# A change to a kernel

A Trainium2 kernel in raw Bass. Each change is traced through the code before it is run; then its result is given, and at the end why.

## The inputs

From the reference program:

~~~python
D_MODEL = 1024
BATCH = 1
SEQ = 256
DEPTH = 2
MEM_LEN = 256
HEAD_DIM = 64
ROPE_THETA = 500000.0
ROPE_DIM = HEAD_DIM // 4
NORM_EPS = 1e-5
POOL_WINDOWS = (2, 4, 8, 16)
POOL_GROUPS = 4
POOL_GROUP_DIM = D_MODEL // 16
POOL_DIM = POOL_GROUPS * POOL_GROUP_DIM
MOBA_HEADS = (D_MODEL - POOL_DIM) // HEAD_DIM
MOBA_DIM = MOBA_HEADS * HEAD_DIM
MOBA_BLOCK = 256
MOBA_TOPK = 3
MOBA_QC = 16
AB_IN = POOL_DIM + 3 * MOBA_DIM
NSA_HEADS = D_MODEL // HEAD_DIM
NSA_GROUPS = 4
NSA_HPG = NSA_HEADS // NSA_GROUPS
NSA_KV_DIM = NSA_GROUPS * HEAD_DIM
CMP_LEN = 32
CMP_STRIDE = 16
CMP_HIDDEN = 4 * HEAD_DIM
SLC_BLOCK = 64
SLC_TOPN = 16
WINDOW = 512
NSA_QC = 32
FORCE_SCORE = 1e4
C_IN = NSA_HEADS * HEAD_DIM + 6 * NSA_KV_DIM + 3 * NSA_HEADS
XA_HEADS = 4
XA_DIM = XA_HEADS * HEAD_DIM
D_FF = 2816
N_EXPERTS = 8
TOP_K = 2
D_FF_EXPERT = 3584
N_EVEN = (DEPTH + 1) // 2
N_ODD = DEPTH // 2
kernel_name = 'hybrid_pool_moba_nsa_moe_decoder'
~~~

The reference program's inputs, by name, type and shape:

~~~text
x: float32 [1, 256, 1024]
mem: float32 [1, 256, 1024]
positions: int32 [256]
norm_g: float32 [2, 3, 1024]
mem_g: float32 [1024]
final_g: float32 [1024]
w_in_ab: float32 [1, 1024, 2560]
pool_w: float32 [1, 4, 64, 64]
pool_scale: float32 [1, 256]
w_out_ab: float32 [1, 1024, 1024]
ffn_w_gate: float32 [1, 1024, 2816]
ffn_w_up: float32 [1, 1024, 2816]
ffn_w_down: float32 [1, 2816, 1024]
w_in_c: float32 [1, 1024, 2608]
cmp_pe_k: float32 [1, 32, 64]
cmp_pe_v: float32 [1, 32, 64]
cmp_k_w1: float32 [1, 2048, 256]
cmp_k_w2: float32 [1, 256, 64]
cmp_v_w1: float32 [1, 2048, 256]
cmp_v_w2: float32 [1, 256, 64]
w_out_c: float32 [1, 1024, 1024]
router_w: float32 [1, 1024, 8]
moe_w_gate: float32 [1, 8, 1024, 3584]
moe_w_up: float32 [1, 8, 1024, 3584]
moe_w_down: float32 [1, 8, 3584, 1024]
xa_wq: float32 [2, 1024, 256]
xa_wkv: float32 [2, 1024, 512]
xa_wo: float32 [2, 256, 1024]
~~~

## The kernel

This version passes the check below. Parts that the changes do not touch are left out, as marked.

~~~python
import math
from contextlib import ExitStack, contextmanager
import numpy as np
import concourse.bass as bass
from concourse import mybir
F32 = mybir.dt.float32
F32R = mybir.dt.float32r
BF16 = mybir.dt.bfloat16
I32 = mybir.dt.int32
U32 = mybir.dt.uint32
ALU = mybir.AluOpType
ACT = mybir.ActivationFunctionType
AX = mybir.AxisListType.X
P = 128
D = 1024
S = 256
TT = S // P
KD = D // P
DH = 64
# ... lines 20 to 24 left out
POOL = 256
MOBA = D - POOL
MOBA_UNITS = MOBA // 256
GROUPS = 4
# ... lines 29 to 31 left out
KV = 256
# ... lines 33 to 38 left out
ESTEP = 512
# ... lines 40 to 48 left out
SCALE = DH ** -0.5
# ... lines 50 to 53 left out
DV = DH + 1
QA0, KA0, VA0 = POOL, POOL + MOBA, POOL + 2 * MOBA
KC0, VC0, KS0 = D, D + KV, D + 2 * KV
VS0 = D + 3 * KV
VW0 = VS0 + GROUPS * DV
KW0 = VW0 + GROUPS * DV
GL0 = KW0 + KV
U_COLS = GL0 + 48
KV_COLS = 256 + 4 * DV
# ... lines 63 to 65 left out
    def value(self, sem):
        n = self.n.get(sem.name, 0)
        per = self.per.get(sem.name, 0)
        return n if self.i is None or not per else self.i * per + n
    def next(self, sem, k=1):
        self.n[sem.name] = self.n.get(sem.name, 0) + k
        return self.value(sem)
    @contextmanager
    def loop(self, eng, start, count, per):
        before = dict(self.n)
# ... lines 76 to 91 left out
def build(nc, x, mem, positions, norm_g, mem_g, final_g, w_in_ab, pool_w, pool_scale, w_out_ab,
# ... lines 93 to 96 left out
    with ctx:
        def sb(name, shape, dt=F32):
# ... lines 99 to 101 left out
        def align(name, into, to=ALIGN, off=0):
# ... lines 103 to 119 left out
        before = sb("before", [P, P], BF16)
# ... lines 121 to 168 left out
        def early(name, shape, dt=F32):
# ... lines 170 to 174 left out
        kvm = early("kvm", [P, 2, TT, KV_COLS])
        mem_x = kvm[:, :, :, :].rearrange("p l t c -> p (l t c)")[:, 0:TT * D].rearrange("p (t d) -> p t d", t=TT)
        kvm_v = kvm[:, :, :, 256:KV_COLS].rearrange("p l t (h d) -> p l t h d", d=DV)
# ... lines 178 to 190 left out
        v_heads = u[:, :, VA0:VA0 + 12 * DV].rearrange("p t (h d) -> p t h d", d=DV)
        align("before_attention", trunk)
        attention = ExitStack()
        att = attention.enter_context(nc.sbuf_tensor("att", [P, 6144], F32))
# ... lines 195 to 199 left out
        probs = [att[:, 4608:6144], att[:, 1536:3072]]
        moba_qT = att[:, 0:1536].rearrange("p (i j s) -> p i j s", i=MOBA_UNITS, j=2)
        moba_kT = att[:, 3072:4608].rearrange("p (i j s) -> p i j s", i=MOBA_UNITS, j=2)
        nsa_probs = [att[:, 4608:6144], att[:, 3072:4608]]
# ... lines 204 to 209 stand in the diff
        vbd = late[0:8 * NCMP, 0:1024].rearrange("p (g h d) -> p g h d", g=2, h=8)
        rt_c = late[:, 1024:2048].rearrange("p (j t h r) -> p j t h r", j=4, t=TT, h=16)
# ... lines 212 to 214 left out
        x_pT = late[:, 0:2048].rearrange("p (k c) -> p k c", k=4)
        x_qT = u[:, 0, D:D + 512].rearrange("p (j s) -> p j s", j=2)
        x_kT = [kvm[:, layer, :, 0:256] for layer in range(2)]
# ... lines 218 to 240 left out
        ps = ctx.enter_context(nc.psum_tensor("ps", [P, 8, 512], F32))
# ... lines 242 to 248 left out
        act_turn_full, act_turn_done = sem("act_turn_full"), sem("act_turn_done")
        dve_turn_full, dve_turn_done = sem("dve_turn_full"), sem("dve_turn_done")
        scores_ready, nmax_ready, probs_ready = sem("scores_ready"), sem("nmax_ready"), sem("probs_ready")
        two_nmax_ready = sem("two_nmax_ready")
        pv_full, pv_done = sem("pv_full"), sem("pv_done")
# ... lines 254 to 372 left out
        def like(dst, src):
            if len(dst.shape) == 4:
                return src.rearrange("p (g h d) -> p g h d", g=2, h=4)
            return by_head(src) if len(dst.shape) == 3 else src
        def prob_of(buf, causal_, tt):
            if causal_ and tt == 0:
                return buf[:, 0:512].rearrange("p (c k) -> p c k", c=4)
            at = 512 if causal_ else tt * 1024
# ... lines 381 to 386 stand in the diff
        def by_dve(causal_, tt, kc):
            return (tt, kc) == (1, 0) if causal_ else kc == 0
# ... lines 389 to 395 left out
        def _(sp):
            t = Tally()
            def load(slot, dsts_srcs, depth):
# ... lines 399 to 404 left out
                for dst, src in dsts_srcs(slot):
                    sp.dma_start(dst, src).then_inc(weights_ready[slot], 16)
# ... lines 407 to 461 left out
            def expert(slot, kind, step, e):
                def of(w):
                    return w[0, bass.ds(e, 1)].rearrange("e r c -> (e r) c")
                if kind == "d":
                    dst = slot_rows(slot, 4)
                    src = of(moe_w_down)[step * ESTEP:(step + 1) * ESTEP, :].rearrange("(k p) n -> p k n", p=P)
                else:
                    dst = slot_cols(slot, ESTEP)
                    src = cols(of(moe_w_gate if kind == "g" else moe_w_up), step * ESTEP, ESTEP)
                sp.dma_start(dst, src).then_inc(weights_ready[slot], 16)
# ... lines 472 to 490 left out
        def _(pool):
# ... lines 492 to 538 left out
            pool.wait_ge(pv_done, 2 * (MOBA_UNITS + 1))
            for rounds_ in range(NE - 1, 2 * NE - 1, TT):
                pool.dma_start(results[rounds_ * P:(rounds_ + TT) * P, :], x[0]).then_inc(results_filled, 16)
            pool.wait_ge(pv_done, 2 * (MOBA_UNITS + 1 + 2 + 8))
# ... lines 543 to 578 left out
        def _(pe):
# ... lines 580 to 636 left out
            def project(n, fresh=None, needs=None, after={}, between=None):
                each = span(n) // n
                b = [acc(tt) for tt in range(TT)]
                for q, ks in enumerate([range(k, min(k + each, KD)) for k in range(0, KD, each)]):
                    if fresh is not None:
                        pe.wait_ge(hT_lo_ready, fresh + ks[-1] // 2 + 1)
# ... lines 643 to 645 left out
                              (k - ks[0]) * n, n, k == 0, k == KD - 1) for tt in range(TT) for k in ks]
                    split_part(terms, acc_full[0] if ks[-1] == KD - 1 else None, weights_used if q == 0 else None,
# ... lines 648 to 654 stand in the diff
                    st = split_part.k % F_STAGES
                    split_part.k += 1
                    for k in range(4 * q, 4 * q + 4):
                        if k % 2 == 0:
                            pe.wait_ge(hT_lo_ready, fresh + k // 2 + 1)
                        for pr in range(2):
                            w = f_w_hi[:, st, (k % 4) * 256 + pr * P:(k % 4) * 256 + (pr + 1) * P]
                            one = pe.matmul(ps[:, b[pr], 0:S], w, hT_hi[:, k, :], start=(k == 0), stop=False, skip_group_check=True)
                            if k == pr == 0:
                                one.then_inc(weights_used, 1)
                            pe.matmul(ps[:, b[pr], 0:S], w, hT_lo[:, k, :], start=False, stop=False, skip_group_check=True)
                    if q == 0:
                        turn_half(xs, 1, x_before)
                    pe.wait_ge(f_lo_ready, t.value(f_lo_ready))
                    for pr in range(2):
                        for k in range(4 * q, 4 * q + 4):
                            mm = pe.matmul(ps[:, b[pr], 0:S], f_w_lo[:, st, (k % 4) * 256 + pr * P:(k % 4) * 256 + (pr + 1) * P],
                                           hT_hi[:, k, :], start=False, stop=(k == KD - 1), skip_group_check=True)
                        if q == 1 and pr == 0:
# ... lines 674 to 679 stand in the diff
                split_part.k += 2
                for c in range(2):
# ... lines 682 to 716 left out
            def turn(blocks, full, done, b, width=P, rows_=P):
                if b in (4, 5):
                    bank_free(full, done)
                for j, blk in enumerate(blocks):
                    mm = pe.transpose(ps[0:width, b, j * rows_:(j + 1) * rows_], blk, ident[0:rows_, 0:rows_])
                mm.then_inc(full, 1)
                t.next(full)
            def act_turn(blocks, width=P, rows_=P):
                turn(blocks, act_turn_full, act_turn_done, 4, width, rows_)
# ... lines 726 to 751 left out
            def turn_probs(a, buf, is_causal, between=None, only=None, last=False):
                for tt, kc in blocks_of(is_causal)[slice(0, None) if only is None else only]:
                    if between is not None and (tt, kc) == (1, 0):
                        between()
                    pe.wait_ge(probs_ready, 2 * a + tt + 1)
                    pr = prob_of(buf, is_causal, tt)
                    blocks = [pr[:, c, kc * P:(kc + 1) * P] for c in range(4)]
                    if last and tt == kc == 1:
                        turn(blocks, act_turn_full, act_turn_done, 0)
                    elif by_dve(is_causal, tt, kc):
                        dve_turn(blocks)
                    else:
# ... lines 764 to 772 stand in the diff
                        pe.wait_ge(pv_done, t.value(pv_full) - 1)
                    mine = [(j, kc) for j, (at, kc) in enumerate(blocks) if at == tt]
                    for c in range(4):
# ... lines 776 to 782 stand in the diff
            def keep_going(bank, n):
                for _ in range(n):
                    pe.matmul(ps[:, bank, :], zeros[:, 0:DH].bitcast(BF16), zeros[:, :].bitcast(BF16), start=True, stop=True,
# ... lines 786 to 797 stand in the diff
                keep_going(6, 10)
                x_turned[layer] = t.value(act_turn_full) + 1
                turn_probs(a, x_probs, False, lambda: keep_going(6, 3))
                y = t.value(xT_full)
                def turn_y(tt):
                    if layer == tt == 0:
                        keep_going(3, 3)
                    pe.wait_ge(heads_ready, t.next(heads_ready))
                    pe.wait_ge(act_turn_done, t.value(act_turn_full))
                    pe.wait_ge(dve_turn_done, t.value(dve_turn_full))
                    for n in range(2):
# ... lines 809 to 815 stand in the diff
                           lambda: turn_y(1))
# ... lines 817 to 846 left out
            for pr in range(2):
                for g in (2 * pr, 2 * pr + 1):
                    at = (g % 2) * DH
                    for st in range(TT):
                        mm = pe.matmul(ps[at:at + DH, 6, pr * S:(pr + 1) * S], u[:, st, g * DH:(g + 1) * DH], band[:, g, st, :],
                                       start=(st == 0), stop=(st == TT - 1), skip_group_check=True)
            mm.then_inc(pooled_full, 1)
            def first_k():
# ... lines 855 to 861 stand in the diff
                for pr in range(2):
                    for j in range(2):
                        half = slice(j * DH, (j + 1) * DH)
                        mm = pe.matmul(ps[half, 7, pr * S:(pr + 1) * S], pw[half, pr, :], pooled[half, pr, :], start=True, stop=True,
                                       skip_group_check=True)
                mm.then_inc(pooled_full, 1)
            pe.wait_ge(roped, 1)
            def moba_turn(i):
                act_turn(pairs_of((QA0 + i * 256, QA0 + i * 256 + P)))
                dve_turn(pairs_of((KA0 + i * 256, KA0 + i * 256 + P)))
            def moba_scores(i, between=None):
# ... lines 873 to 903 stand in the diff
                    after={0: lambda: moba_y(2)})
            fresh = t.value(xT_full)
            project(512, after={1: lambda: turn_half(xs, 0, x_before)})
            cross(0, fresh)
            fresh = t.value(xT_full) - 2
            def bank_of(s):
                return 4 + 2 * (1 - s % 2)
            def gate_up(s, parts, fresh=None, between=None):
                for q in parts:
                    if fresh is not None:
                        pe.wait_ge(hT_lo_ready, fresh + q + 1)
# ... lines 915 to 956 left out
            fresh = t.value(xT_full)
# ... lines 958 to 993 left out
            def compressed():
# ... lines 995 to 1004 left out
                mm.then_inc(dve_turn_full, 1)
                t.next(dve_turn_full)
            def cmp_scores():
                bank_free(dve_turn_full, dve_turn_done)
                pe.wait_ge(pv_done, t.value(pv_full))
# ... lines 1010 to 1020 left out
                mm.then_inc(dve_turn_full, 1)
# ... lines 1022 to 1026 left out
            def cmp_weighted():
                pe.wait_ge(act_turn_done, t.value(act_turn_full))
                for p in range(2):
                    for tt in range(TT):
                        pe.wait_ge(pv_done, t.value(pv_full) - 1)
                        pe.matmul(ps[:, 6 + tt, :], pcT[:, p, tt * P:(tt + 1) * P],
                                  vbd[:, p, :, :].rearrange("p h d -> p (h d)"), start=True, stop=True).then_inc(pv_full, 1)
                        t.next(pv_full)
            nsa = scores.k
            def nsa_scores(a, between=None):
                p, hp, br = a // 4, a // 2 % 2, a % 2
# ... lines 1038 to 1044 stand in the diff
                at = m // 2 * 512 + m % 2 * P
                y_turn(pairs_of((at, at + 256)))
# ... lines 1047 to 1052 left out
            pe.wait_ge(act_turn_done, t.value(act_turn_full))
            pe.wait_ge(dve_turn_done, t.value(dve_turn_full))
# ... lines 1055 to 1063 left out
            pe.wait_ge(act_turn_done, q1)
# ... lines 1065 to 1077 left out
            pe.wait_ge(act_turn_done, q2)
            pe.wait_ge(dve_turn_done, k1)
# ... lines 1080 to 1086 left out
            pe.wait_ge(act_turn_done, q3)
# ... lines 1088 to 1104 left out
            fresh = t.value(xT_full)
# ... lines 1106 to 1126 left out
            logits(6).then_inc(dve_turn_full, 1)
# ... lines 1128 to 1133 left out
            pe.matmul(ps[:, b, NE:2 * NE], before[:, :], member[:, 1, :], start=False, stop=True).then_inc(dve_turn_full, 1)
# ... lines 1135 to 1262 left out
        def _(sc_):
            t = Tally()
            def step(ins):
                ins.then_inc(act_step, 1)
# ... lines 1267 to 1273 stand in the diff
            def high(slot, q, width=PART, at=None):
                at = q * PART if at is None else at
                n = t.value(f_hi_ready)
                if t.i is not None or n >= F_STAGES:
                    sc_.wait_ge(f_part_used, n - F_STAGES + 1)
                sc_.activation(f_w_hi[:, high.k % F_STAGES, 0:width], ring[:, slot % RING, at:at + width],
                               ACT.Copy).then_inc(f_hi_ready, 1)
                t.next(f_hi_ready)
                high.k += 1
# ... lines 1283 to 1313 left out
            def exps(a, buf, is_causal, between=None, scale=None, two_first=None):
                for tt in range(TT):
                    if tt and between is not None:
                        between()
                    keys = P if is_causal and tt == 0 else S
                    pr = prob_of(buf, is_causal, tt)
                    if tt or two_first is None:
                        sc_.wait_ge(nmax_ready, 2 * a + tt + 1)
                    else:
                        sc_.wait_ge(two_nmax_ready, two_first)
                    for c in range(4):
                        if tt == 0 and c == 2 and two_first is not None:
                            sc_.wait_ge(nmax_ready, 2 * a + 1)
                        ins = sc_.activation(pr[:, c, :], ps[:, 2 * tt + c // 2, c % 2 * keys:(c % 2 + 1) * keys], ACT.Exp,
                                             bias=nmax[:, a % 2, 4 * tt + c:4 * tt + c + 1],
                                             scale=1.0 if scale is None else scale[:, tt:tt + 1])
                    ins.then_inc(probs_ready, 1)
            def turn_probs(to, is_causal, last=False):
                for k, (tt, kc) in enumerate(blocks_of(is_causal)):
# ... lines 1333 to 1339 stand in the diff
            def k_stands(layer):
                sc_.wait_ge(act_turn_full, t.next(act_turn_full))
                sc_.activation(x_kT[layer], ps[:, 4, :].rearrange("p (j s) -> p j s", j=2), ACT.Copy, scale=SCALE).then_inc(act_turn_done, 1)
            def cross(layer, slot, then=None):
# ... lines 1344 to 1356 left out
                sc_.activation(x_qT[:, 0, :], ps[:, (c - 1) % 2, 0:S], ACT.Copy).then_inc(acc_free[0], 1)
                sc_.activation(first_table[:, :], half_pi[:, :], ACT.Exp)
# ... lines 1359 to 1365 stand in the diff
                    sc_.wait_ge(xT_full, t.next(xT_full))
                    sc_.activation(hT_hi[:, 6:8, tt * P:(tt + 1) * P], ps[:, 4 + tt, 0:2 * P].rearrange("p (k s) -> p k s", k=2),
                                   ACT.Copy).then_inc(hT_hi_ready, 1)
# ... lines 1369 to 1384 left out
            for src in (pool_scale[0].rearrange("(k p) -> k p", p=P),
                        cmp_pe_k[0].rearrange("(j r) d -> j (r d)", r=2), cmp_pe_v[0].rearrange("(j r) d -> j (r d)", r=2)):
                sc_.dma_start(other_rows[rows_at:rows_at + src.shape[0], :], src).then_inc(rows_loaded, 16)
# ... lines 1388 to 1410 left out
            sc_.activation(cos[:, :, :], red[:, 1], ACT.Sin, scale=-1.0, bias=half_pi[:, 0:1]).then_inc(tables_ready, 1)
# ... lines 1412 to 1431 left out
            k_stands(0)
            take(kv_pieces(1, 0), m_rstd[:, 0:1])
            def moba_q(i):
                turned_block(moba_qT[:, i, :, :].rearrange("p j s -> p (j s)"), scale=SCALE)
# ... lines 1436 to 1454 stand in the diff
            arrived(8)
            for q in range(4):
# ... lines 1457 to 1475 left out
            def silus(s):
                for tt in range(TT):
                    sc_.activation(sgate[:, tt * FSTEP:(tt + 1) * FSTEP], ps[:, bank_of(s) + tt, 0:FSTEP], ACT.Silu,
                                   scale=rstd[:, tt:tt + 1]).then_inc(silu_ready, 1)
            def save_turned(s):
                sc_.wait_ge(turned, t.next(turned))
                sc_.activation(aT_hi[:, s % 2, :], ps[:, bank_of(s), :], ACT.Copy).then_inc(aT_hi_ready, 1)
# ... lines 1483 to 1549 left out
            def nsa_exps(a, between=None):
                exps(4 + a, nsa_probs[a % 2], True, between)
            gelu(0)
            nsa_q(0)
# ... lines 1554 to 1580 stand in the diff
            y_high(y_rows(3))
            high(MOE_FIRST - 4, 3)
# ... lines 1583 to 1597 left out
            def high_e(slot, parts=range(PARTS)):
                for q in parts:
# ... lines 1600 to 1604 left out
                    sc_.activation(w_hi[:, high_e.k % STAGES, :], raw(slot, q), ACT.Copy).then_inc(hi_ready, 1)
# ... lines 1606 to 1608 left out
            def scale_tokens(tt):
                sc_.wait_ge(tokens_gained, tt + 1)
                sc_.activation(h[:, tt, :], h[:, tt, :], ACT.Copy, scale=rstd[:, tt:tt + 1]).then_inc(tokens_ready, 1)
            def save_x():
                sc_.wait_ge(gathered, t.next(gathered))
                sc_.activation(x_hi[:, :, :].rearrange("p (b a) c -> p b (a c)", b=2), ps[:, 2:4, :], ACT.Copy).then_inc(x_hi_ready, 1)
            def save_down():
                sc_.activation(result[:, :].rearrange("p (c n) -> p c n", c=2), ps[:, 0:2, :], ACT.Copy).then_inc(result_ready, 1)
            def e_save_turned():
                sc_.wait_ge(e_turned, t.next(e_turned))
                sc_.activation(a_hi[:, :, :].rearrange("p a b -> p (a b)"), ps[:, 6, :], ACT.Copy).then_inc(a_hi_ready, 1)
            def expert(slots, first_=False, last_=False):
                for s in range(ESTEPS):
# ... lines 1622 to 1629 left out
                    if s == 5 and last_:
                        sc_.wait_ge(selT_full, t.next(selT_full))
                        sc_.activation(selT[:, :], ps[:, 7, 0:S], ACT.Copy).then_inc(selT_ready, 1)
# ... lines 1633 to 1656 left out
            for c in range(2):
                sc_.wait_ge(last_full[c], 1)
                sc_.activation(out_hi[:, c * 512:(c + 1) * 512], ps[:, c, :], ACT.Copy).then_inc(last_hi_ready, 1)
# ... lines 1660 to 1670 left out
            for tt in range(TT):
                sc_.wait_ge(gained, tt + 1)
                sc_.wait_ge(last_rstd_ready, tt + 1)
                sc_.activation(h[:, tt, 0:512], h[:, tt, 0:512], ACT.Copy, scale=rstd[:, tt:tt + 1]).then_inc(out_ready[0], 1)
# ... lines 1675 to 1677 left out
        def _(ve):
            t = Tally()
            def step(ins):
                ins.then_inc(dve_step, 1)
                ve.wait_ge(dve_step, t.next(dve_step))
# ... lines 1683 to 1689 stand in the diff
            def low(slot, q, width=PART, at=None):
                at = q * PART if at is None else at
                if slot != low.slot:
                    low.slot, low.ended = slot, t.value(f_hi_ready)
                ve.wait_ge(f_hi_ready, t.next(f_hi_ready))
                st = low.k % F_STAGES
                ve.tensor_tensor(f_w_lo[:, st, 0:width], ring[:, slot % RING, at:at + width],
                                 f_w_hi[:, st, 0:width].bitcast(F32), ALU.subtract).then_inc(f_lo_ready, 1)
                low.k += 1
# ... lines 1699 to 1741 left out
                        if j and q == min(1, len(widths(n)) - 1):
                            take(pieces(j - 1, 1), rstd[:, 1:2], low.ended)
# ... lines 1744 to 1751 stand in the diff
                    if by is not None and tt == 0:
                        for par, stands in enumerate((two_nmax_ready, nmax_ready)):
                            two = mine[:, 2 * par:2 * par + 2]
                            step(ve.tensor_reduce(two, ps[:, par, :].rearrange("p (j k) -> p j k", j=2), AX, ALU.max, negate=True))
                            ve.tensor_scalar(two, two, by[:, 0:1], None, ALU.mult).then_inc(stands, 1)
                        continue
                    ins = ve.tensor_reduce(mine.rearrange("p (b j) -> p b j", b=2),
                                           ps[:, 2 * tt:2 * tt + 2, 0:2 * keys].rearrange("p b (j k) -> p b j k", j=2), AX, ALU.max,
                                           negate=True)
                    if by is not None:
                        step(ins)
                        ins = ve.tensor_scalar(mine, mine, by[:, tt:tt + 1], None, ALU.mult)
                    ins.then_inc(nmax_ready, 1)
# ... lines 1765 to 1781 stand in the diff
                    step(ve.reciprocal(by, got[:, :, DH]))
                    if gate_of is not None:
                        now = coef[:, 4 * tt:4 * tt + 4]
                        step(ve.tensor_tensor(now.rearrange("p (b j) -> p b j", b=2), by.rearrange("p (b j) -> p b j", b=2),
                                              gate_of(tt), ALU.mult))
                        by = now
                    by = by.rearrange("p (b j) -> p b j", b=2).unsqueeze(3).to_broadcast([P, 2, 2, DH])
                    got = got[:, :, 0:DH].rearrange("p (b j) d -> p b j d", b=2)
                    if gate_of is None or fresh:
                        ve.tensor_tensor(dst_of(tt), got, by, ALU.mult).then_inc(pv_done, 1)
                        ve.wait_ge(pv_done, t.value(pv_full))
                        if each is not None:
                            ve.nop().then_inc(heads_ready, 1)
                            each(tt)
                    else:
                        ve.tensor_tensor(branch[:, tt], got, by, ALU.mult).then_inc(pv_done, 1)
                        ve.wait_ge(pv_done, t.value(pv_full))
                        step(ve.tensor_tensor(dst_of(tt), dst_of(tt), branch[:, tt], ALU.add))
# ... lines 1800 to 1809 left out
            def in_pairs(cols):
                return cols.rearrange("p (j b d) -> p b j d", j=2, b=2)
            def cross(layer, slot, then=None):
                low(slot, 0)
                turn_half(3 * layer + 1, 0)
                parts = t.value(f_hi_ready) - 1
                low(slot, 1)
# ... lines 1817 to 1829 stand in the diff
                    ve.wait_ge(hT_hi_ready, t.next(hT_hi_ready))
# ... lines 1831 to 1847 left out
            ve.wait_ge(dve_turn_done, 1)
# ... lines 1849 to 1902 left out
            def weighted_pools():
                ve.wait_ge(pooled_full, 2)
# ... lines 1905 to 1935 stand in the diff
            y_low(slice(6, 8))
# ... lines 1937 to 2010 left out
            def split_kv():
                for v in range(2):
                    ve.wait_ge(kv_split, v + 1)
                    for f in range(2):
                        src = ps[:, 4 + v, :].rearrange("p (g n j) -> p (g n) j", g=GROUPS, n=16)
# ... lines 2016 to 2023 left out
            for m in (1, 3):
                turned_block(qcT[:, m, :, :].rearrange("p j s -> p (j s)"), scale=SCALE)
            ve.wait_ge(acc_free[0], 18)
            ve.wait_ge(acc_free[1], 18)
# ... lines 2028 to 2034 stand in the diff
            def nsa_k(p):
                turned_block(nsa_kT[:, p, :, :].rearrange("p b s -> p (b s)"))
            def compressed():
                ve.wait_ge(dve_turn_full, t.next(dve_turn_full))
# ... lines 2039 to 2046 left out
                ve.nop().then_inc(dve_turn_done, 1)
                ve.nop().then_inc(cmp_kv_ready, 1)
            def cmp_shift():
                ve.wait_ge(dve_turn_full, t.next(dve_turn_full))
# ... lines 2051 to 2054 left out
                ins.then_inc(dve_turn_done, 1)
                ve.wait_ge(dve_turn_done, t.value(dve_turn_full))
# ... lines 2057 to 2070 left out
            def nsa_result(a):
                p, hp, br = a // 4, a // 2 % 2, a % 2
                def dst(tt):
                    return u[:, tt, p * 512:(p + 1) * 512].rearrange("p (b h d) -> p b h d", b=2, h=4)[:, :, 2 * hp:2 * hp + 2, :]
                def gate_of(tt):
# ... lines 2076 to 2079 left out
            def cmp_result():
                for p in range(2):
                    for tt in range(TT):
                        ve.wait_ge(pv_full, t.next(pv_full))
# ... lines 2084 to 2088 left out
                        ins.then_inc(pv_done, 1)
                ve.wait_ge(pv_done, t.value(pv_full))
                ve.nop().then_inc(heads_ready, 2)
            ve.wait_ge(gates_ready, 1)
            nsa_k(0)
# ... lines 2094 to 2128 stand in the diff
            low(MOE_FIRST - 4, 2)
            y_low(y_rows(3))
# ... lines 2131 to 2148 left out
            ve.wait_ge(dve_turn_full, t.next(dve_turn_full))
# ... lines 2150 to 2161 left out
            ve.wait_ge(dve_turn_full, t.next(dve_turn_full))
# ... lines 2163 to 2294 left out
~~~

## The check

Each version is built for the chip and then run in the instruction-level simulator with its race detector on. The run must end, and the outputs must be finite and agree with the reference within bounds. A version can fail by a data race, a semaphore race, a deadlock, NaN or inf, wrong values, a read of memory that it has not written, or a refusal by the build. The simulator fills memory that was never written with NaN and refuses most reads of bytes that still belong to an earlier tile.

## Change 1, to the kernel above

~~~diff
--- before.py
+++ after.py
@@ -204,6 +204,7 @@
         nsa_qT = att[:, 0:2048].rearrange("p (m j s) -> p m j s", m=4, j=2)
         nsa_kT = att[:, 2048:3072].rearrange("p (g b s) -> p g b s", g=2, b=2)
         pT = flat_band[:, 0:1536].rearrange("p (k c) -> p k c", k=3)
+        MOBA_OTHER, NSA_OTHER = (KA0, KA0 + 512), (VC0, KW0)
         pcT = flat_band[0:8 * NCMP, 1536:2048].rearrange("p (g s) -> p g s", g=2)
         X = flat_band[:, :].rearrange("p (v f g n j) -> p v f g n j", v=2, f=2, g=GROUPS, n=16)
         late = h[:, :, :].rearrange("p t d -> p (t d)")
@@ -381,6 +382,17 @@
             return buf[:, at:at + 1024].rearrange("p (c k) -> p c k", c=4)
         def slot_of(is_causal, k):
             return k if is_causal else (k + 2) % 4
+        def home(other, k):
+            if other is None:
+                return pT[:, k, :]
+            return u[:, k, other[0]:other[0] + 512] if k < 2 else u[:, :, other[1]:other[1] + 256]
+        def home_block(other, k, c):
+            if other is None or k < 2:
+                return home(other, k)[:, c * P:(c + 1) * P]
+            return u[:, c // 2, other[1] + c % 2 * P:other[1] + (c % 2 + 1) * P]
+        def from_bank(bank, dst, n, rows_=P):
+            src = ps[0:rows_, bank, 0:n]
+            return src.rearrange("p (t c) -> p t c", t=2) if len(dst.shape) == 3 else src
         def blocks_of(causal_):
             return [(tt, kc) for tt in range(TT) for kc in range(TT) if not causal_ or kc <= tt]
         TWO_BLOCKS, LAST_BLOCK = slice(0, 2), slice(2, 3)
@@ -648,7 +660,7 @@
                                between if q == 0 else None)
                     if q in after:
                         after[q]()
-            def turned_q(fresh):
+            def turned_q(fresh, beside=None):
                 b = [acc(pr) for pr in range(2)]
                 for q in range(2):
                     pe.wait_ge(f_hi_ready, t.next(f_lo_ready))
@@ -674,6 +686,8 @@
                             mm.then_inc(acc_full[0], 1)
                     mm.then_inc(f_part_used, 1)
                     t.next(f_part_used)
+                    if q == 0 and beside is not None:
+                        beside()
             def by_columns(hi_of, lo_of, bank_of, full, start, needs=None, insert=None, early=None):
                 pe.wait_ge(f_lo_ready, t.next(f_lo_ready, 2))
                 st = [(split_part.k + k) % F_STAGES for k in range(2)]
@@ -764,9 +778,9 @@
                         act_turn(blocks)
                     turn_probs.stand[a, tt] = (t.value(act_turn_full), t.value(dve_turn_full))
             turn_probs.stand = {}
-            def weighted(a, to, v_of, is_causal, halfway=None):
+            def weighted(a, to, v_of, is_causal, halfway=None, tts=range(TT)):
                 blocks = blocks_of(is_causal)
-                for tt in range(TT):
+                for tt in tts:
                     pe.wait_ge(act_turn_done, turn_probs.stand[a, tt][0])
                     pe.wait_ge(dve_turn_done, turn_probs.stand[a, tt][1])
                     if t.value(pv_full) >= 2:
@@ -776,7 +790,7 @@
                         if tt == 1 and c == 2 and halfway is not None:
                             halfway()
                         for n, (j, kc) in enumerate(mine):
-                            mm = pe.matmul(ps[:, 6 + tt, c * DV:(c + 1) * DV], to[:, slot_of(is_causal, j), c * P:(c + 1) * P], v_of(c // 2, c % 2, kc),
+                            mm = pe.matmul(ps[:, 6 + tt, c * DV:(c + 1) * DV], to(slot_of(is_causal, j), c), v_of(c // 2, c % 2, kc),
                                            start=(n == 0), stop=(n == len(mine) - 1))
                     mm.then_inc(pv_full, 1)
                     t.next(pv_full)
@@ -786,12 +800,15 @@
                               skip_group_check=True)
             def half_of(par):
                 return slice(par * DH, (par + 1) * DH)
-            def turn_k(layer):
-                act_turn([kvm[:, layer, tt, pr * P:(pr + 1) * P] for pr in range(2) for tt in range(TT)])
+            def keys_of(layer):
+                return [kvm[:, layer, tt, pr * P:(pr + 1) * P] for pr in range(2) for tt in range(TT)]
+            def second_k():
+                pe.wait_ge(pv_done, t.value(pv_full))
+                turn(keys_of(1), dve_turn_full, dve_turn_done, 7)
             def cross(layer, fresh):
                 def q_stands(j):
                     pe.wait_ge(acc_free[j], acc.n[j])
-                turned_q(fresh)
+                turned_q(fresh, second_k if layer == 0 else None)
                 a = scores.k
                 scores(lambda par, j: x_qT[half_of(par), j, :], lambda par, j: x_kT[layer][half_of(par), j, :], False,
                        q_stands=q_stands)
@@ -809,7 +826,7 @@
                         mm = pe.transpose(ps[:, 4 + tt, n * P:(n + 1) * P], u[:, tt, n * P:(n + 1) * P], ident[:, :])
                     mm.then_inc(xT_full, 1)
                     t.next(xT_full)
-                weighted(a, x_pT, lambda par, j, kc: kvm_v[:, layer, kc, 2 * j + par, :], False, lambda: turn_y(0))
+                weighted(a, lambda k, c: x_pT[:, k, c * P:(c + 1) * P], lambda par, j, kc: kvm_v[:, layer, kc, 2 * j + par, :], False, lambda: turn_y(0))
                 at = [slice(tt * P, (tt + 1) * P) for tt in range(TT)]
                 by_columns(lambda k, tt: hT_hi[:, 6 + k, at[tt]], lambda k, tt: hT_lo[:, 6 + k, at[tt]], lambda tt, c: acc(tt),
                            acc_full, True, lambda tt: pe.wait_ge(hT_lo_ready, y + tt + 1), lambda: turn_half(xs, 0, x_before),
@@ -855,7 +872,7 @@
                 for tt in range(TT):
                     pe.wait_ge(acc_free[tt], 6)
                 turned_stand()
-                turn_k(0)
+                act_turn(keys_of(0))
             project(512, after={1: first_k})
             def pool_weights():
                 pe.wait_ge(pooled_ready, 1)
@@ -873,31 +890,36 @@
                 pe.wait_ge(act_turn_done, i + 2)
                 pe.wait_ge(dve_turn_done, i + 2)
                 scores(lambda par, j: moba_qT[half_of(par), i, j, :], lambda par, j: moba_kT[half_of(par), i, j, :], True, between)
-            def moba_weighted(i):
-                weighted(i, pT, lambda par, j, kc: v_heads[:, kc, 4 * i + 2 * j + par, :], True)
+            def moba_weighted(i, tts=range(TT)):
+                weighted(i, lambda k, c: home_block(MOBA_OTHER if i == 1 else None, k, c),
+                         lambda par, j, kc: v_heads[:, kc, 4 * i + 2 * j + par, :], True, tts=tts)
             def moba_y(i):
                 y_turn(pairs_of((QA0 + i * 256, QA0 + i * 256 + P)))
             turned_stand()
             y_turn.stand = t.value(xT_full)
             moba_turn(0)
             moba_turn(1)
-            pool_weights()
             x_stands()
             moba_scores(0)
             moba_turn(2)
-            moba_scores(1)
+            moba_scores(1, pool_weights)
             turn_probs(0, probs[0], True, only=TWO_BLOCKS)
-            moba_scores(2, lambda: turn_probs(0, probs[0], True, only=LAST_BLOCK))
-            turn_k(1)
-            keep_going(6, 10)
+            def first_rows():
+                turn_probs(0, probs[0], True, only=LAST_BLOCK)
+                moba_weighted(0, [0])
+            moba_scores(2, first_rows)
+            turn_probs(1, probs[1], True, only=TWO_BLOCKS)
             pe.wait_ge(pooled_ready, 2)
-            moba_weighted(0)
-            turn_probs(1, probs[1], True)
+            moba_weighted(0, [1])
+            turn_probs(1, probs[1], True, only=LAST_BLOCK)
+            moba_weighted(1, [0])
+            turn_probs(2, probs[0], True, only=slice(0, 1))
             moba_y(0)
-            moba_weighted(1)
-            turn_probs(2, probs[0], True, last=True)
+            moba_weighted(1, [1])
+            turn_probs(2, probs[0], True, only=slice(1, 3), last=True)
+            moba_weighted(2, [0])
             moba_y(1)
-            moba_weighted(2)
+            moba_weighted(2, [1])
             pe.wait_ge(probs_ready, 2 * MOBA_UNITS)
             y = t.value(xT_full)
             project(512, needs=[(yT_lo_ready, 1)] + [(hT_lo_ready, y - 1 + i) for i in range(MOBA_UNITS)],
@@ -1038,7 +1060,7 @@
                 scores(lambda par, j: nsa_qT[half_of(par), 2 * p + hp, j, :], lambda par, j: nsa_kT[half_of(par), p, br, :], True, between)
             def nsa_weighted(a):
                 p, br = a // 4, a % 2
-                weighted(nsa + a, pT, lambda par, j, kc: v_heads[:, kc, 4 * br + 2 * p + par, :], True)
+                weighted(nsa + a, lambda k, c: home_block(None, k, c), lambda par, j, kc: v_heads[:, kc, 4 * br + 2 * p + par, :], True)
             def nsa_probs_turn(a, only=None):
                 turn_probs(nsa + a, nsa_probs[a % 2], True, only=only, last=a == 7)
             def nsa_y(m):
@@ -1267,7 +1289,7 @@
                 sc_.wait_ge(act_step, t.next(act_step))
             def turned_block(dst, n=512, rows_=P, scale=1.0, bank=4):
                 sc_.wait_ge(act_turn_full, t.next(act_turn_full))
-                sc_.activation(dst, ps[0:rows_, bank, 0:n], ACT.Copy, scale=scale).then_inc(act_turn_done, 1)
+                sc_.activation(dst, from_bank(bank, dst, n, rows_), ACT.Copy, scale=scale).then_inc(act_turn_done, 1)
             def arrived(slot, loads=1):
                 w = weights_ready[slot % RING]
                 sc_.wait_ge(w, t.next(w, 16 * loads))
@@ -1333,7 +1355,7 @@
                     if not is_causal and (tt, kc) == (0, 1):
                         t.next(act_turn_full)
                     elif not by_dve(is_causal, tt, kc):
-                        turned_block(to[:, slot_of(is_causal, k), :], bank=0 if last and tt == kc == 1 else 4)
+                        turned_block(to(slot_of(is_causal, k)), bank=0 if last and tt == kc == 1 else 4)
             def y_high(ks):
                 sc_.wait_ge(xT_full, t.next(xT_full))
                 sc_.activation(hT_hi[:, ks, :], ps[:, 5, :].rearrange("p (k s) -> p k s", k=2), ACT.Copy).then_inc(hT_hi_ready, 1)
@@ -1359,7 +1381,7 @@
                 high(slot + 1, 1)
                 sc_.wait_ge(rstd_ready, t.next(rstd_ready))
                 exps(3 + 9 * layer, x_probs, False, scale=rstd, two_first=layer + 1)
-                turn_probs(x_pT, False)
+                turn_probs(lambda k: x_pT[:, k, :], False)
                 if then is not None:
                     then()
                 for tt in range(TT):
@@ -1436,19 +1458,19 @@
             moba_q(0)
             moba_q(1)
             exps(0, probs[0], True, lambda: moba_q(2))
-            exps(1, probs[1], True, lambda: turned_block(pT[:, 0, :]))
-            turned_block(pT[:, 2, :])
-            k_stands(1)
+            exps(1, probs[1], True, lambda: turned_block(home(None, 0)))
+            turned_block(home(None, 2))
+            exps(2, probs[0], True, lambda: turned_block(home(MOBA_OTHER, 0)))
+            turned_block(home(MOBA_OTHER, 2))
+            turned_block(home(None, 0))
+            y_high(slice(2, 4))
             sc_.wait_ge(pooled_ready, 2)
             sc_.activation(hT_hi[:, 0:2, :], u[:, 0:2, 0:S], ACT.Copy).then_inc(yT_hi_ready, 1)
-            exps(2, probs[0], True)
-            turn_probs(pT, True)
-            y_high(slice(2, 4))
             arrived(7)
             high(7, 0)
-            turn_probs(pT, True, last=True)
+            turned_block(home(None, 2), bank=0)
+            high(7, 1)
             y_high(slice(4, 6))
-            high(7, 1)
             high(7, 2)
             y_high(slice(6, 8))
             high(7, 3)
@@ -1554,27 +1576,27 @@
             nsa_exps(0, lambda: nsa_q(1))
             nsa_exps(1)
             gelu(1)
-            turn_probs(pT, True)
+            turn_probs(lambda k: home(None, k), True)
             nsa_exps(2, lambda: nsa_q(2))
-            turn_probs(pT, True)
+            turn_probs(lambda k: home(None, k), True)
             nsa_exps(3, lambda: nsa_q(3))
-            turn_probs(pT, True)
+            turn_probs(lambda k: home(None, k), True)
             sc_.wait_ge(cmp_shifted, 1)
             sc_.activation(ec[:, :, :, :], sc[:, :, :, :], ACT.Exp).then_inc(cmp_exp, 1)
             nsa_exps(4)
-            turn_probs(pT, True)
+            turn_probs(lambda k: home(None, k), True)
             nsa_exps(5, lambda: turned_block(pcT[:, :, :].rearrange("p g s -> p (g s)"), rows_=8 * NCMP))
-            turn_probs(pT, True)
+            turn_probs(lambda k: home(None, k), True)
             nsa_exps(6)
-            turn_probs(pT, True)
+            turn_probs(lambda k: home(None, k), True)
             nsa_exps(7, lambda: y_high(y_rows(0)))
-            turn_probs(pT, True)
+            turn_probs(lambda k: home(None, k), True)
             y_high(y_rows(1))
             t.next(weights_ready[(MID_FIRST + len(IN_C)) % RING], 16)
             t.next(weights_ready[(MID_FIRST + len(IN_C) + 1) % RING], 16)
             arrived(MOE_FIRST - 4)
             high(MOE_FIRST - 4, 0)
-            turn_probs(pT, True, last=True)
+            turn_probs(lambda k: home(None, k), True, last=True)
             y_high(y_rows(2))
             high(MOE_FIRST - 4, 1)
             high(MOE_FIRST - 4, 2)
@@ -1683,7 +1705,7 @@
             def turned_block(dst, n=512, scale=None):
                 ve.wait_ge(dve_turn_full, t.next(dve_turn_full))
                 if scale is None:
-                    ins = ve.tensor_copy(dst, ps[:, 5, 0:n])
+                    ins = ve.tensor_copy(dst, from_bank(5, dst, n))
                 else:
                     ins = ve.tensor_scalar(dst, ps[:, 5, 0:n], scale, None, ALU.mult)
                 ins.then_inc(dve_turn_done, 1)
@@ -1744,8 +1766,10 @@
             def heads_stand():
                 ve.wait_ge(dve_step, t.value(dve_step))
                 ve.nop().then_inc(heads_ready, 1)
-            def tops(a, is_causal, by=None):
-                for tt in range(TT):
+            def tops(a, is_causal, by=None, between=None):
+                for tt in range(TT):
+                    if tt and between is not None:
+                        between()
                     keys = P if is_causal and tt == 0 else S
                     ve.wait_ge(scores_ready, 2 * a + tt + 1)
                     mine = nmax[:, a % 2, 4 * tt:4 * tt + 4]
@@ -1765,17 +1789,17 @@
             def turn_probs(to, is_causal, layer=None):
                 for k, (tt, kc) in enumerate(blocks_of(is_causal)):
                     if by_dve(is_causal, tt, kc):
-                        turned_block(to[:, slot_of(is_causal, k), :])
+                        turned_block(to(slot_of(is_causal, k)))
                     elif not is_causal and tt == 0:
                         ve.wait_ge(act_turn_full, x_turned[layer])
-                        ve.tensor_copy(to[:, slot_of(is_causal, k), :], ps[:, 4, :]).then_inc(act_turn_done, 1)
+                        ve.tensor_copy(to(slot_of(is_causal, k)), ps[:, 4, :]).then_inc(act_turn_done, 1)
             def y_low(ks):
                 t.next(xT_full)
                 ve.wait_ge(hT_hi_ready, t.next(hT_hi_ready))
                 ve.tensor_tensor(hT_lo[:, ks, :], ps[:, 5, :].rearrange("p (k s) -> p k s", k=2),
                                  hT_hi[:, ks, :].bitcast(F32), ALU.subtract).then_inc(hT_lo_ready, 1)
-            def weighted(dst_of, gate_of=None, fresh=False, each=None):
-                for tt in range(TT):
+            def weighted(dst_of, gate_of=None, fresh=False, each=None, tts=range(TT)):
+                for tt in tts:
                     ve.wait_ge(pv_full, t.next(pv_full))
                     got = by_head(ps[:, 6 + tt, 0:4 * DV], DV)
                     by = rinv[:, 4 * tt:4 * tt + 4]
@@ -1817,13 +1841,16 @@
                 add_both(1, parts)
                 low(slot + 1, 0)
                 turn_half(3 * layer + 1, 1)
+                if layer == 0:
+                    ve.wait_ge(dve_turn_full, t.next(dve_turn_full))
+                    ve.tensor_scalar(x_kT[1], from_bank(7, x_kT[1], 512), SCALE, None, ALU.mult).then_inc(dve_turn_done, 1)
                 root()
                 others(1)
                 b = acc(1, f_part_used, parts + 2)
                 ve.tensor_copy(x_qT[:, 1, :], ps[:, b, 0:S]).then_inc(acc_free[1], 1)
                 tops(3 + 9 * layer, False, rstd)
                 low(slot + 1, 1)
-                turn_probs(x_pT, False, layer)
+                turn_probs(lambda k: x_pT[:, k, :], False, layer)
                 if then is not None:
                     then()
                 def y_lows(tt):
@@ -1905,31 +1932,32 @@
                 for pr in range(2):
                     ins = ve.tensor_scalar(pooled[:, pr, :], ps[:, 7, pr * S:(pr + 1) * S], pscale[:, pr:pr + 1], None, ALU.mult)
                 ins.then_inc(pooled_ready, 1)
-            def moba_result(i):
-                weighted(lambda tt: in_pairs(u[:, tt, QA0 + i * 256:QA0 + (i + 1) * 256]))
+            def moba_result(i, tt):
+                weighted(lambda tt: in_pairs(u[:, tt, QA0 + i * 256:QA0 + (i + 1) * 256]), tts=[tt])
             def moba_k(i):
                 turned_block(moba_kT[:, i, :, :].rearrange("p j s -> p (j s)"))
             moba_k(0)
             moba_k(1)
             tops(0, True)
             moba_k(2)
-            tops(1, True)
-            weighted_pools()
+            tops(1, True, between=weighted_pools)
+            turned_block(home(None, 1))
+            tops(2, True, between=lambda: moba_result(0, 0))
+            turned_block(home(MOBA_OTHER, 1))
+            moba_result(0, 1)
+            heads_stand()
+            moba_result(1, 0)
+            y_low(slice(2, 4))
+            moba_result(1, 1)
+            heads_stand()
+            turned_block(home(None, 1))
             ve.wait_ge(yT_hi_ready, 1)
             ve.tensor_tensor(hT_lo[:, 0:2, :], u[:, 0:2, 0:S], hT_hi[:, 0:2, :].bitcast(F32), ALU.subtract).then_inc(yT_lo_ready, 1)
-            turn_probs(pT, True)
-            tops(2, True)
-            moba_result(0)
-            heads_stand()
-            turn_probs(pT, True)
-            y_low(slice(2, 4))
-            moba_result(1)
-            heads_stand()
-            turn_probs(pT, True)
+            moba_result(2, 0)
+            ve.wait_ge(act_turn_full, 10)
+            low(7, 0)
             y_low(slice(4, 6))
-            ve.wait_ge(act_turn_full, 11)
-            low(7, 0)
-            moba_result(2)
+            moba_result(2, 1)
             heads_stand()
             low(7, 1)
             low(7, 2)
@@ -2028,7 +2056,7 @@
             for c0 in (KS0, KW0):
                 v = u[:, :, c0:c0 + KV].rearrange("p t (h d) -> p t h d", d=DH)
                 rotate(rt_c, v[:, :, :, 0:HALF], v[:, :, :, HALF:ROPE], v[:, :, :, 0:HALF], v[:, :, :, HALF:ROPE], 4)
-            ve.wait_ge(act_turn_full, 15)
+            ve.wait_ge(act_turn_full, 14)
             v = u[:, :, 0:D].rearrange("p t (h d) -> p t h d", d=DH)
             rotate(rt_c, v[:, :, :, 0:HALF], v[:, :, :, HALF:ROPE], v[:, :, :, 0:HALF], v[:, :, :, HALF:ROPE], 16)
             ve.nop().then_inc(roped, 1)
@@ -2094,35 +2122,35 @@
             tops(4, True)
             tops(5, True)
             nsa_k(1)
-            turn_probs(pT, True)
+            turn_probs(lambda k: home(None, k), True)
             tops(6, True)
             compressed()
             nsa_result(0)
-            turn_probs(pT, True)
+            turn_probs(lambda k: home(None, k), True)
             tops(7, True)
             cmp_shift()
             nsa_result(1)
-            turn_probs(pT, True)
+            turn_probs(lambda k: home(None, k), True)
             tops(8, True)
             nsa_result(2)
-            turn_probs(pT, True)
+            turn_probs(lambda k: home(None, k), True)
             cmp_weigh()
             tops(9, True)
             nsa_result(3)
-            turn_probs(pT, True)
+            turn_probs(lambda k: home(None, k), True)
             tops(10, True)
             cmp_result()
             nsa_result(4)
-            turn_probs(pT, True)
+            turn_probs(lambda k: home(None, k), True)
             tops(11, True)
             y_low(y_rows(0))
             nsa_result(5)
-            turn_probs(pT, True)
+            turn_probs(lambda k: home(None, k), True)
             y_low(y_rows(1))
             nsa_result(6)
-            turn_probs(pT, True)
+            turn_probs(lambda k: home(None, k), True)
             y_low(y_rows(2))
-            ve.wait_ge(act_turn_full, 36)
+            ve.wait_ge(act_turn_full, 35)
             low(MOE_FIRST - 4, 0)
             nsa_result(7)
             low(MOE_FIRST - 4, 1)
~~~

### Trace

1. Hunks, in order.
 - `MOBA_OTHER, NSA_OTHER`: column pairs of `u`. `NSA_OTHER` has no printed use.
 - `home`, `home_block`: destinations for turned probabilities, either `pT` or key columns of `u`, and their blocks; `from_bank`: the PSUM source, shaped like the destination.
 - `turned_q(fresh, beside)`: a hook after q == 0. `weighted` gains `tts`, and `to` becomes a callable.
 - `turn_k` becomes `keys_of`. The second layer's keys are turned by `second_k` into bank 7, on `dve_turn_full/done`.
 - PE MoBA order is split by token tile. `pool_weights` moves inside `moba_scores(1)`. `keep_going(6, 10)` before the MoBA results is dropped.
 - ACT: `turned_block` uses `from_bank`, the MoBA order is new, `k_stands(1)` is gone.
 - DVE: `tops` gains `between`, `cross(0)` scales bank 7 into `x_kT[1]`, the MoBA order is new, and constants go 11→10, 15→14, 36→35.
 - NSA call sites receive lambdas.

2. Shapes. KA0 = 256 + 768 = 1024. `home(MOBA_OTHER, 0)` is `u[:, 0, 1024:1536]`, k = 1 is `u[:, 1, 1024:1536]`, and k = 2 is `u[:, :, 1536:1792]`, shape [P,2,256]. VA0 = 1792, so values are untouched. For k = 2, chunk c lies at tile c//2, columns 1536 + (c%2)·128. `from_bank` splits 512 as t = 2 by 256, so bank columns c·128 land exactly where `home_block` reads. The k < 2 case is a plain [P,512]. Widths agree. `u` already supplies `v_heads`, the other operand of the same matmul, so the stationary slice from it is an SBUF operand of the same tensor and dtype.

3. Are the keys still needed when overwritten? After `roped` 1, keys are read by `moba_turn(0..2)` only, and these PE transposes precede `turn_probs(1, ...)`. ACT writes `home(MOBA_OTHER, 0)` only after the `act_turn_full` of a later transpose, DVE likewise. The Trainium skill (TensorE) says matmuls complete in program order, so that increment covers the older reads. `x_qT` overlaps `u[:, 0, 1024:1536]`, but it is written in `cross(0)` after `acc_full` of a projection that follows `moba_weighted(1)`. No overlap in time.

4. Does unit 2 overwrite `pT` before unit 0 is weighted? ACT's second `home(None, 0)` waits for `turn_probs(2, ..., slice(0, 1))`, issued after `moba_weighted(0, [1])`. The second `home(None, 1)` and `home(None, 2)` follow later still. Closed by the same completion order.

5. Counts. `act_turn_full`: first keys 1, queries 2–4, unit 0's two ACT blocks 5–6, unit 1's 7–8, unit 2's 9–10. So 10 is the last probability turn, where 11 formerly counted `turn_k(1)`. Later constants lose one likewise: 14 and 35. `dve_turn_full` gains one, in `cross(0)`; the printed later waits use `t.value`, `t.next` or names such as k1. Waits in left-out lines cannot be checked.

6. The first half, run by hand. ACT: exps(0), with q(2) inside. PE: scores(0), turn 2, scores(1) with `pool_weights` as its hook. DVE: tops(0), k(2), tops(1) tile 0, then `weighted_pools` waiting `pooled_full` 2. Could the hook sit after scores(1) tile 1? The body of `scores` is left out, but either placement reaches `pool_weights` without anything DVE does after it. PE then turns (0,0) and (1,0) of unit 0. For scores(2) tile 0, probs_ready 3 needs only nmax 3.
 `first_rows`: `act_turn` of (1,1) needs the preceding ACT bank drained, which `turned_block(home(None, 0))` does between the two exps(1) halves. `moba_weighted(0, [0])` uses `stand[0, 0]`, set by TWO_BLOCKS. No circular wait.

7. Bank 6 in `moba_weighted(0, [0])` now precedes `pe.wait_ge(pooled_ready, 2)`. Who still reads bank 6? The pooling sums there are consumed before `pooled_ready` 1 as named, and `pool_weights` begins with `pe.wait_ge(pooled_ready, 1)` earlier on PE. The DVE lines that drain bank 6 are left out. Bank 7 holds the pool product: `[1]` goes there, and `pooled_ready` 2 is still waited first.

8. The second half. PE: turn unit 1 (0,0),(1,0); weighted(0,[1]) with pv_full 1, no pv wait; turn (1,1), needing ACT `home(MOBA_OTHER, 0)`, which sits inside exps(2) after tile 0. weighted(1,[0]): pv_full 2, waits pv_done 1, produced by `moba_result(0, 0)` between halves of tops(2). That needs pv_full 1, issued in `first_rows` before scores(2) tile 1. Satisfied.
 turn(2, first block) waits for `home(MOBA_OTHER, 2)` on ACT. exps(2) tile 1 needs nmax 6, and DVE reaches it after `moba_result(0, 0)`. `moba_y(0)` needs heads 1, after `moba_result(0, 1)`. weighted(1,[1]) waits pv_done 2. Block (1,0) of unit 2 reuses bank 5 after y(0): ACT `y_high(2,4)`, then DVE `y_low`, come ahead of DVE's matching `turned_block(home(None, 1))`.

9. The tail. weighted(2,[0]): pv_full 4, waits 3, met by `moba_result(1, 0)`. `moba_y(1)` needs heads 2, after `moba_result(1, 1)`. DVE then waits `yT_hi_ready`, which ACT posts after `y_high(2,4)`; then `moba_result(2, 0)`, pv_full 5; act_turn_full 10, already issued; low(7,0), with high(7,0) ahead of it on ACT; y_low(4,6). weighted(2,[1]) waits pv_done 4 and ACT's last turn. `moba_result(2, 1)` is sixth. DVE and ACT sequences match the PE order, and banks 6 and 7 still alternate, so `t.value(pv_full) - 1` guards the right bank.

10. `probs[0]` reuse: exps(2) tile 1 follows scores_ready 6, which follows `first_rows` and its (1,1) transpose. Tile 0 follows scores_ready 5, after (0,0). Reads are finished. The bank-0 last turn waits probs_ready 6, after ACT's reads of the scores.

11. `second_k`. `turn(..., 7)` skips `bank_free`, since 7 is not in (4, 5); before it comes `pe.wait_ge(pv_done, t.value(pv_full))`, 6, so DVE's last MoBA read of bank 7 is done. DVE waits `dve_turn_full` after `turn_half(..., 1)`; PE issues `turn_half(xs, 1, ...)`, q0's low terms, then `second_k`. PE needs `low(slot, 0)`, the first half and `add_both(1, parts)`, all earlier on DVE. No cycle.
 Could `turn_half` itself use bank 7? Its lines are left out, so that remains unseen.
 The result `x_kT[1]` is [P,2,256]: `keys_of` orders pair then tile, so bank columns pr·256 + s match index t = pr. Scale SCALE is kept. The overwritten K columns are the transposes' source, finished by the semaphore. `cross(0)`'s `weighted` waits `dve_turn_done` at a stand that includes this turn, before bank 7 is written again and well before `cross(1)`.

12. Engine rules: `tensor_scalar` reads PSUM and writes SBUF with one tensor input, legal. ACT's 3-D output is legal. A late-bound `tt` in `moba_result` is shadowed by the inner lambda's own `tt`; `tts=[tt]` uses the argument.

13. Weighing. No printed line gives a cycle or an unordered pair. The riskiest new access is the bank 7 transpose in `second_k`. Its closing line against the MoBA results is `pe.wait_ge(pv_done, t.value(pv_full))`, and its leftover doubt is the unseen `turn_half`. Next is the early bank 6 write, closed by `pooled_ready` 1. The forecast is a pass.

Verdict before the run: it passes the check (chance of passing: 73 in 100).

### Result

The version passed the check. It also gave the right result on a Trainium2 chip.

## Why change 1 passed

A near version deadlocked:

~~~text
DeadlockException: Deadlock detected!
simulate(): machine quiescent with 23 timeline(s) still parked — deadlock:
  core 0 I-156: parked on SemWait { wait: SyncWait { sync_type: semaphore, id: 118, ant_name: Some("weights_used"), wait_mode: sem_ge_imm, wait_value: Some(41), wait_reg: None }, receive_overhead_ns: 0 }
  core 0 I-2679: parked on SemWait { wait: SyncWait { sync_type: semaphore, id: 133, ant_name: Some("roped"), wait_mode: sem_ge_imm, wait_value: Some(2), wait_reg: None }, receive_overhead_ns: 12 }
[cut]
~~~

From that version to this one:

~~~diff
--- before.py
+++ after.py
@@ -2057,5 +2057,5 @@
                 v = u[:, :, c0:c0 + KV].rearrange("p t (h d) -> p t h d", d=DH)
                 rotate(rt_c, v[:, :, :, 0:HALF], v[:, :, :, HALF:ROPE], v[:, :, :, 0:HALF], v[:, :, :, HALF:ROPE], 4)
-            ve.wait_ge(act_turn_full, 15)
+            ve.wait_ge(act_turn_full, 14)
             v = u[:, :, 0:D].rearrange("p t (h d) -> p t h d", d=DH)
             rotate(rt_c, v[:, :, :, 0:HALF], v[:, :, :, HALF:ROPE], v[:, :, :, 0:HALF], v[:, :, :, HALF:ROPE], 16)
@@ -2151,5 +2151,5 @@
             turn_probs(lambda k: home(None, k), True)
             y_low(y_rows(2))
-            ve.wait_ge(act_turn_full, 36)
+            ve.wait_ge(act_turn_full, 35)
             low(MOE_FIRST - 4, 0)
             nsa_result(7)
~~~

The easiest break was a fixed semaphore count. The change moves the second layer's key turn off `act_turn` and onto `turn(keys_of(1), dve_turn_full, dve_turn_done, 7)`, so every later `act_turn_full` total is one lower. The printed code recounts: keys 1, three query turns to 4, two ACT blocks for each of three MoBA units to 10, where the old program had 11. `ve.wait_ge(act_turn_full, 14)` and `ve.wait_ge(act_turn_full, 35)` follow that shift, as 11 to 10 does.

The near version kept 15 and 36. DVE posts `ve.nop().then_inc(roped, 1)` only after the wait for 15. The message shows I-2679 parked on `roped` 2; its engine is not named, and it is likely PE, which alone issues the turns that raise `act_turn_full`. So PE waits for DVE, and DVE for a turn that PE has yet to issue. The `weights_used` 41 wait is likely a consequence. Whether 36 alone would hang is not run, since the run stops earlier.

The rule, from the code and the message: a wait's constant must not exceed the increments that can precede it without that wait.

The trace in hindsight. The forecast was right. Step 5 decided it: it recounts 10 against 11 and carries the loss of one to 14 and 35, the lines on which the near version differs. It does not count up to 14 or 35, nor say that keeping 15 would close a circle through `roped`; step 13 ranked bank 7 first instead. Steps 6, 8 and 10 rest partly on where the left-out body of `scores` calls its hook, step 7 on unseen drains of bank 6, and step 11 on unseen `turn_half` lines. The pass settles, for the simulator's check, the doubts about left-out waits in step 5 and about bank 7 in step 11; the stated right result on a Trainium2 chip is separate evidence.

To carry over. When a change moves a transpose from one semaphore to another, lower by one every later wait on the old semaphore that is written as a plain number and whose count included the moved turn, and check what the waiter posts next that the producer needs.
